# A change to a kernel

A Trainium2 kernel in Tile. Each change is traced through the code before it is run; then its result is given, and at the end why.

## The inputs

From the reference program:

~~~python
D_MODEL = 2048
BATCH = 1
SEQ = 256
DEPTH = 2
HEAD_DIM = 128
N_GROUPS = 4
GROUP_HEADS = (D_MODEL // HEAD_DIM) // N_GROUPS
GROUP_WIDTH = GROUP_HEADS * HEAD_DIM
MIX_WIDTH = N_GROUPS * GROUP_WIDTH
DIFF_HEADS = GROUP_HEADS
DIFF_QK_DIM = HEAD_DIM // 2
CONV_CH = GROUP_WIDTH
CONV_WIDTH = 31
GQA_Q_HEADS = GROUP_HEADS
GQA_KV_HEADS = GROUP_HEADS // 2
NA_HEADS = GROUP_HEADS
NA_KH_MAX = 8
NA_KW = 16
GRID_W = 64
Q_BLOCK = 128
ROPE_THETA = 10000.0
FFN_HIDDEN = ((8 * D_MODEL + 3 * 256 - 1) // (3 * 256)) * 256
EPS = 1e-6
SPLIT_SIZES = (
    DIFF_HEADS * 2 * DIFF_QK_DIM, DIFF_HEADS * 2 * DIFF_QK_DIM, DIFF_HEADS * HEAD_DIM,
    2 * CONV_CH,
    GQA_Q_HEADS * HEAD_DIM, GQA_KV_HEADS * HEAD_DIM, GQA_KV_HEADS * HEAD_DIM,
    NA_HEADS * HEAD_DIM, NA_HEADS * HEAD_DIM, NA_HEADS * HEAD_DIM,
)
IN_COLS = sum(SPLIT_SIZES)
kernel_name = "hybrid_parallel_heads_encoder"
_drawn_inputs = setup_inputs
def setup_inputs(seed: int = 0) -> dict:
    key = jax.random.key(seed)
    ks = jax.random.split(key, 24)
    L, D, F = DEPTH, D_MODEL, FFN_HIDDEN
    f32 = jnp.float32
    def nrm(k, shape, scale):
        return jax.random.normal(k, shape, f32) * scale
    def gain(k, shape):
        return 1.0 + 0.05 * jax.random.normal(k, shape, f32)
    return {
        "x": nrm(ks[0], (BATCH, SEQ, D), 1.0),
        "norm_mix_pre": gain(ks[1], (L, D)),
        "norm_mix_post": gain(ks[2], (L, D)),
        "norm_ffn_pre": gain(ks[3], (L, D)),
        "norm_ffn_post": gain(ks[4], (L, D)),
        "w_in": nrm(ks[5], (L, D, IN_COLS), D ** -0.5),
        "w_out": nrm(ks[6], (L, MIX_WIDTH, D), MIX_WIDTH ** -0.5),
        "diff_lambda": nrm(ks[7], (L, 4, DIFF_QK_DIM), 0.1),
        "diff_subln": gain(ks[8], (L, HEAD_DIM)),
        "conv_dw": nrm(ks[9], (L, CONV_WIDTH, CONV_CH), CONV_WIDTH ** -0.5),
        "conv_dw_b": nrm(ks[10], (L, CONV_CH), 0.02),
        "conv_ln_g": gain(ks[11], (L, CONV_CH)),
        "conv_ln_b": nrm(ks[12], (L, CONV_CH), 0.02),
        "conv_pw": nrm(ks[13], (L, CONV_CH, CONV_CH), CONV_CH ** -0.5),
        "conv_pw_b": nrm(ks[14], (L, CONV_CH), 0.02),
        "gqa_q_norm": gain(ks[15], (L, HEAD_DIM)),
        "gqa_k_norm": gain(ks[16], (L, HEAD_DIM)),
        "na_rpb": nrm(ks[17], (L, NA_HEADS, 2 * NA_KH_MAX - 1, 2 * NA_KW - 1), 0.1),
        "ffn_gate": nrm(ks[18], (L, D, F), D ** -0.5),
        "ffn_up": nrm(ks[19], (L, D, F), D ** -0.5),
        "ffn_down": nrm(ks[20], (L, F, D), F ** -0.5),
    }
def setup_inputs(seed=0):
    import zlib
    import numpy as np
    out = dict(_drawn_inputs(seed))
    spreads = {}
    factors = {'conv_ln_b': 3.811, 'gqa_q_norm': 8.0, 'gqa_k_norm': 8.0, 'na_rpb': 2.898}
    for name, (base, spread) in spreads.items():
        noise = np.random.default_rng([zlib.crc32(name.encode()), seed]).standard_normal(out[name].shape)
        drawn = base * np.exp(spread * noise) if base else spread * noise
        out[name] = __import__('jax').numpy.asarray(drawn.astype(out[name].dtype))
    for name, factor in factors.items():
        out[name] = (out[name] * factor).astype(out[name].dtype)
    return out
~~~

## The kernel

This version passes the check below. Parts that the changes do not touch are left out, as marked.

~~~python
import math
from contextlib import ExitStack
import numpy as np
import concourse.bass as bass
import concourse.tile as tile
from concourse import mybir
from concourse._compat import with_exitstack
from concourse.masks import make_identity
F32 = mybir.dt.float32
F32R = mybir.dt.float32r
AF = mybir.ActivationFunctionType
ALU = mybir.AluOpType
AX = mybir.AxisListType
PSUM = bass.MemoryType.PSUM
DRAM = bass.MemoryType.DRAM
P = 128
L = 2
S = 256
T = S // P
D = 2048
KD = D // P
FF = 5632
NJ = FF // 512
KF = FF // P
EPS = 1e-6
TAPS = 31
PAD = TAPS // 2
GRID = 64
HD = 128
RPB = 15 * 31
SLOTS = 14
NRAW = 3
NSPLIT = 7
RAMP = 3
CONV_LEAD = 1.5
LATENCY = 0.4
LC_AT = 12
STATS_AT = 20
IN_ORDER, OUT_ORDER = "BCADV", "CBAD"
START, FIRST, REGULAR, LAST = [2, 2, 4, 4, 4], [6, 5, 5], [4, 4, 4, 4], [4, 4, 3, 5]
FIRST_X = ((0, 0, 0), (1, 1, 0), (6, 0, 1), (10, 1, 1), (13, 0, 2), (17, 1, 2), (21, 0, 3), (25, 1, 3))
class Unit:
    def __init__(self, phase, pair, k, raw, half):
        self.phase, self.pair, self.k, self.raw, self.half = phase, pair, k, raw, half
        self.hi = self.lo = None
class Raw:
    def __init__(self, k, parts, gain):
        self.k, self.parts, self.gain = k, parts, gain
        self.tile = None
class Step:
    def __init__(self, phase, pair, tok, unit, banks):
        self.phase, self.pair, self.tok, self.unit, self.banks = phase, pair, tok, unit, banks
        self.first = self.last = self.frees = False
        self.pre = []
class Paced:
    def __init__(self, trunk, engine, name):
        self.trunk, self.engine, self.name = trunk, engine, name
    def __getattr__(self, op):
        f = getattr(self.engine, op)
        def issue(*args, **kw):
            sized = args[:2] if op.startswith("reduce") else args[:1] or [kw["out"]]
            n = max(int(np.prod(x.shape[1:])) for x in sized)
            self.trunk.spend(self.name, op, n, args, kw)
            return f(*args, **kw)
        return issue
class Engines:
    def __init__(self, trunk, nc):
        self.tensor = Paced(trunk, nc.tensor, "PE")
        self.vector = Paced(trunk, nc.vector, "DVE")
        self.scalar = Paced(trunk, nc.scalar, "ACT")
        self.gpsimd = Paced(trunk, nc.gpsimd, "Pool")
        self.sync, self.queue = nc.sync, nc.scalar
class Trunk:
    def __init__(self, ctx, tc, a):
        self.tc, self.a = tc, a
        self.nc = Engines(self, tc.nc)
        self.at = {"PE": 0.0, "ACT": 0.0, "DVE": 0.0, "Pool": 0.0}
# ... lines 78 to 80 left out
        pool = lambda name, bufs, **kw: ctx.enter_context(tc.tile_pool(name=name, bufs=bufs, **kw))
# ... lines 82 to 84 left out
        self.tp = pool("temps", 3)
# ... lines 86 to 88 left out
        self.pd = pool("spill", 1, space=DRAM)
        self.open = {"sc": 0, "tp": 0}
        self.gens = []
        self.units, self.raws, self.steps = [], [], []
# ... lines 93 to 98 left out
    def name(self, s):
        self.uid += 1
        return f"{s}_{self.uid}"
    def slot(self, shape, dtype=F32, name="slot"):
        return self.sp.tile([P] + shape, dtype, tag="slot", name=self.name(name))
    def tmp(self, shape, name="tmp", dtype=F32):
        return self.tp.tile([P] + shape, dtype, tag="tmp", name=self.name(name))
    def small(self, n, name="small"):
        return self.tp.tile([P, n], F32, tag="small", bufs=12, name=self.name(name))
    def bank(self, which, shape=(512,)):
        pool = {"sc": self.psc, "tp": self.ptp}[which]
        return pool.tile([P] + list(shape), F32, tag=which, name=self.name(which))
    def claim(self, which, n=1):
        limit = 2
        while self.open[which] + n > limit:
            yield
        self.open[which] += n
    def free(self, which, n=1):
        self.open[which] -= n
    def spend(self, engine, op, n, args, kw):
# ... lines 119 to 134 left out
        at = self.at
        at[engine] = max(at[engine], at["PE"], 0.0 if engine == "PE" else self.chain) + cost
        self.chain = max(self.chain, at[engine])
    def mark(self, *key):
        self.made[key] = self.made.get(key, 0) + 1
    def until(self, n, *key):
        while self.made.get(key, 0) < n:
            yield
    def rsqrt(self, out, sums, n, inv):
        nc = self.nc
        m = self.small(n, "ms")
        nc.vector.tensor_scalar(m, sums, inv, EPS, op0=ALU.mult, op1=ALU.add)
        nc.gpsimd.tensor_tensor(out, m, self.mhalf[:, 0:n], op=ALU.pow)
    def split_hi_lo(self, dst, src):
        hi, lo = dst
        self.nc.scalar.activation(hi, src, AF.Copy)
        self.nc.vector.tensor_tensor(lo, src, hi.bitcast(F32), op=ALU.subtract)
    def load(self, r, between):
        r.tile = self.wp.tile([P, 2, 1024], F32, tag="raw", bufs=NRAW, name=self.name("raw"))
# ... lines 154 to 165 left out
    def loads_to(self, n, between=()):
        while self.next_raw < min(n, len(self.raws)):
            self.load(self.raws[self.next_raw], between)
            self.next_raw += 1
    def split_hi(self, u):
        self.chain = 0.0
        u.hi = self.wp.tile([P, 1024], F32R, tag="hi", name=self.name("whi"))
        w, gain = u.raw.tile[:, u.half, :], u.raw.gain
        if gain is None:
            self.nc.scalar.activation(u.hi, w, AF.Copy)
        else:
            self.nc.scalar.activation(u.hi, w, AF.Copy, scale=gain[:, u.k:u.k + 1])
    def split_lo(self, u):
        self.chain = 0.0
        u.lo = self.wp.tile([P, 1024], F32R, tag="lo", name=self.name("wlo"))
        w, gain, hi = u.raw.tile[:, u.half, :], u.raw.gain, u.hi.bitcast(F32)
        if gain is None:
            self.nc.vector.tensor_tensor(u.lo, w, hi, op=ALU.subtract)
        else:
            self.nc.vector.scalar_tensor_tensor(
                u.lo, w, gain[:, u.k:u.k + 1], hi, op0=ALU.mult, op1=ALU.subtract
            )
    def splits_to(self, n, needed):
        n = min(n, len(self.units))
        while self.next_split < n:
            r = self.next_split // 2
            self.loads_to(r + 1)
            self.split_hi(self.units[self.next_split])
            if self.next_split > self.next_lo:
                self.lo_next()
            self.next_split += 1
        while self.next_lo < min(needed + 1, n):
            self.lo_next()
    def lo_next(self):
        self.split_lo(self.units[self.next_lo])
        self.next_lo += 1
        if self.next_lo % 2 == 0:
            self.loads_to(self.next_lo // 2 + NRAW)
    def plan(self, phase, pair, parts, ks, groups, gain):
# ... lines 205 to 213 left out
        at = 0
        for g in groups:
            one_by_one = gain is None and pair == 1 and at + g == len(units)
            for tok in range(T):
                for banks in ((0,), (1,)) if one_by_one else ((0, 1),):
                    for i in range(at, at + g):
                        s = Step(phase, pair, tok, units[i], banks)
                        s.first, s.last = i == 0, i + 1 == len(units)
                        s.frees = tok == T - 1 and 1 in banks
                        self.steps.append(s)
            at += g
    def lhs(self, phase, k, tok):
        kind, l = phase
        c = k // 4
        if kind in ("in", "gu"):
            t, key = self.xT[c], ("x", phase, c, tok)
        elif kind == "out":
            t, key = self.mixT[c], ("mix", l, c)
        else:
            t, key = self.hT[c], ("h", l, c, tok)
        if key not in self.made:
            return None
        return [t[:, i, k % 4, tok * P:(tok + 1) * P] for i in range(2)]
    def products(self, s):
        nc = self.nc
        if s.first:
            for b in range(2):
                self.acc[s.phase, s.pair, s.tok, b] = self.pacc.tile(
# ... lines 242 to 244 left out
        xh, xl = self.lhs(s.phase, u.k, s.tok)
        banks = [self.acc[s.phase, s.pair, s.tok, b] for b in range(2)]
        for b in s.banks:
            cs = slice(b * 512, (b + 1) * 512)
            nc.tensor.matmul(banks[b], xh, u.hi[:, cs], start=s.first, stop=False)
            nc.tensor.matmul(banks[b], xh, u.lo[:, cs], start=False, stop=False)
        for b in s.banks:
            nc.tensor.matmul(banks[b], xl, u.hi[:, b * 512:(b + 1) * 512], start=False, stop=s.last)
    def spawn(self, g):
        self.gens.append([g, 0.0])
    def tick(self):
# ... lines 256 to 268 left out
    def wait(self):
        self.at["PE"] += 0.2
        self.tick()
        self.fill()
    def fill(self):
        if self.conv_work and self.at["DVE"] < self.at["PE"] + CONV_LEAD:
            if next(self.conv_work, self) is self:
                self.conv_work = None
    def run(self):
        used = 0
        for i, s in enumerate(self.steps):
            for f in s.pre:
                f()
            self.fill()
            self.tick()
            self.splits_to(min(used + NSPLIT, i + RAMP), s.unit.index)
            self.fill()
            while self.lhs(s.phase, s.unit.k, s.tok) is None:
# ... lines 287 to 289 left out
            if s.last:
                self.done(s.phase, s.pair, s.tok, s.banks)
        while self.gens:
            self.wait()
    def constants(self):
        nc, a, c = self.nc, self.a, self.cp
        self.ident = c.tile([P, P], F32, name="ident")
        make_identity(nc, self.ident)
        self.mhalf = c.tile([P, 8], F32, name="mhalf")
        nc.vector.memset(self.mhalf, -0.5)
        gains = c.tile([P, 2, L, KD], F32, name="gains")
        nc.queue.dma_start(gains, a["gains"])
        self.gpre = {n: [gains[:, i, l] for l in range(L)] for i, n in enumerate(("in", "gu"))}
        self.rstd = c.tile([P, T], F32, name="rstd")
        self.ssx = c.tile([P, T, 4], F32, name="ssx")
        self.ssm = c.tile([P, T, 4], F32, name="ssm")
    def tables(self):
        t = self.cp.tile([P, 832], F32, name="tables")
        self.nc.sync.dma_start(t, self.a["tables"])
        at = 0
        self.rope = {}
        for n, w in (("cos_a", 64), ("sin_a", 64), ("cos_c", HD), ("sin_c", HD)):
            self.rope[n] = t[:, at:at + T * w].rearrange("p (t w) -> p t w", t=T)
            at += T * w
        self.window = t[:, at:at + GRID]
    def lambdas(self):
        nc, c = self.nc, self.cp
        both = self.slot([2048], F32, "lambda")
        n = L * 2 * 64
        nc.sync.dma_start(both[:, 0:2 * n],
                          self.a["diff_lambda"].rearrange("l a d -> (l a d)").partition_broadcast(P))
        lp = both[:, 0:2 * n].rearrange("p (l a b d) -> p l a b d", l=L, a=2, b=2)
        pr = both[:, 2 * n:3 * n].rearrange("p (l a d) -> p l a d", l=L, a=2)
        sm = self.small(2 * L, "lsum").rearrange("p (l a) -> p l a", l=L)
        self.neg_lam = c.tile([P, L], F32, name="neg_lam")
        yield
        yield
        for l in range(L):
            nc.vector.tensor_tensor(pr[:, l], lp[:, l, :, 0, :], lp[:, l, :, 1, :], op=ALU.mult)
        nc.vector.reduce_sum(sm, pr, axis=AX.X)
        yield
        nc.scalar.activation(sm, sm, AF.Exp)
        yield
        for l in range(L):
            nc.vector.scalar_tensor_tensor(
                self.neg_lam[:, l:l + 1], sm[:, l, 1:2], self.lam_init(l), sm[:, l, 0:1],
                op0=ALU.subtract, op1=ALU.subtract,
            )
    @staticmethod
    def lam_init(l):
        return 0.8 - 0.6 * math.exp(-0.3 * l)
    def square_sum(self, src, out, n=(512,), bias=0.0):
        junk = self.tp.tile([P] + list(n), mybir.dt.bfloat16, tag="junk", bufs=1, name=self.name("junk"))
        self.nc.scalar.activation(junk, src, AF.Square, bias=bias, accum_out=out)
    def transpose_x(self, phase, tok, c):
        nc = self.nc
        yield from self.claim("tp")
        if tok == 0:
            self.xT[c] = self.slot([2, 4, S], F32R, "xT")
        b = self.bank("tp", (4, P))
        for i in range(4):
            k = 4 * c + i
            nc.tensor.transpose(b[:, i], self.x[tok][:, k * P:(k + 1) * P], self.ident)
        dst = [self.xT[c][:, i, :, tok * P:(tok + 1) * P] for i in range(2)]
        self.split_hi_lo(dst, b)
        self.mark("x", phase, c, tok)
        yield
        self.free("tp")
    def x_stats(self, tok):
        for c in range(4):
            self.square_sum(self.x[tok][:, c * 512:(c + 1) * 512], self.ssx[:, tok, c:c + 1])
    def x_rstd(self, phase, tok):
        m = self.small(1, "xs")
        self.nc.vector.reduce_sum(m, self.ssx[:, tok], axis=AX.X)
        self.rsqrt(self.rstd[:, tok:tok + 1], m, 1, 1.0 / D)
        self.mark("rstd", phase, tok)
    def start(self):
        for tok in range(T):
            self.x[tok] = self.slot([D], F32, "x")
        self.load_x(0, 0, 1)
        self.loads_to(1, [lambda: self.load_x(1, 0, 1)])
        self.loads_to(2)
        for tok in range(T):
            self.load_x(tok, 1, 1)
        self.loads_to(3)
        for tok in range(T):
            self.load_x(tok, 2, 2)
    def load_x(self, tok, c, n):
        rows, cs = slice(tok * P, (tok + 1) * P), slice(c * 512, (c + n) * 512)
        self.nc.sync.dma_start(self.x[tok][:, cs], self.a["x"][rows, cs])
    def first_x(self):
        def stats(tok):
            self.x_stats(tok)
            yield
            self.x_rstd(("in", 0), tok)
        for at, tok, c in FIRST_X:
            self.steps[at].pre.append(lambda tok=tok, c=c: self.spawn(self.transpose_x(("in", 0), tok, c)))
        for tok in range(T):
            self.steps[STATS_AT + 2 * tok].pre.append(lambda tok=tok: self.spawn(stats(tok)))
    def squares(self, phase, pair, tok, b):
        at = 2 * pair + b
        self.square_sum(self.acc[phase, pair, tok, b], self.ssm[:, tok, at:at + 1])
    def gained(self, phase, pair, tok, b):
        if (phase, pair) not in self.mg:
            self.mg[phase, pair] = self.slot([T, 1024], F32, "mg")
        cs = slice(pair * 1024 + b * 512, pair * 1024 + (b + 1) * 512)
        self.nc.vector.tensor_tensor(self.mg[phase, pair][:, tok, b * 512:(b + 1) * 512],
                                     self.acc[phase, pair, tok, b], self.gpost[:, cs], op=ALU.mult)
    def post_banks(self, phase, pair, tok, banks):
        for b in banks:
            self.squares(phase, pair, tok, b)
            self.gained(phase, pair, tok, banks[-1] - b + banks[0])
        yield
    def post(self, phase, tok, last):
# ... lines 404 to 409 left out
        def new_x(c):
            cs = slice(c * 512, (c + 1) * 512)
            nc.vector.scalar_tensor_tensor(
                self.x[tok][:, cs], self.mg[phase, c // 2][:, tok, (c % 2) * 512:(c % 2 + 1) * 512], r,
                self.x[tok][:, cs], op0=ALU.mult, op1=ALU.add,
            )
        rows = slice(tok * P, (tok + 1) * P)
        if last:
            for c in range(4):
                new_x(c)
                nc.sync.dma_start(self.a["out"][rows, c * 512:(c + 1) * 512],
                                  self.x[tok][:, c * 512:(c + 1) * 512])
            return
        yield
        new_x(0)
        new_x(1)
        then = ("gu", phase[1]) if phase[0] == "out" else ("in", phase[1] + 1)
        for c in range(4):
            yield
            self.spawn(self.transpose_x(then, tok, c))
            if c + 2 < 4:
                new_x(c + 2)
        self.x_stats(tok)
        nc.sync.dma_start(self.xd[rows, :], self.x[tok])
        yield
        self.x_rstd(then, tok)
    def ffn_half(self, phase, j, tok):
# ... lines 437 to 447 left out
        if tok == 0:
            self.hd[j] = self.pd.tile([S, 512], F32, name=self.name("h_blocks"))
        nc.sync.dma_start(self.hd[j][tok * P:(tok + 1) * P, :], b.rearrange("p q m -> p (q m)"))
        if tok == T - 1:
            for _ in range(4):
                yield
            yield from self.turned(phase[1], j)
    def turned(self, l, j):
        t = self.tp.tile([P, 8, P], F32, tag="ht", bufs=1, name=self.name("ht"))
        for q in range(4):
            src = self.hd[j][:, q * P:(q + 1) * P].rearrange("(t p) m -> p t m", p=32)
            self.nc.sync.dma_start(t[32 * q:32 * q + 32], src)
        for _ in range(6):
            yield
        self.hT[j] = self.slot([2, 4, S], F32R, "hT")
        dst = [self.hT[j][:, i].rearrange("p k (t n) -> p k t n", t=8) for i in range(2)]
        self.split_hi_lo(dst, t.rearrange("p t (k n) -> p k t n", k=4))
        for tok in range(T):
            self.mark("h", l, j, tok)
    def layer_consts(self, l):
# ... lines 468 to 471 left out
        at = 0
        def part(n, shape):
            nonlocal at
            w = int(np.prod(shape))
            t = lc[:, at:at + w]
            at += w
            if len(shape) > 1:
                names = "abc"[:len(shape)]
                t = t.rearrange(f"p ({' '.join(names)}) -> p {' '.join(names)}", **dict(zip(names, shape)))
            v[n] = t
            return t
        for n in ("gqa_q_norm", "gqa_k_norm", "diff_subln"):
            part(n, (HD,))
        nc.sync.dma_start(lc[:, 0:at], a["heads"][l].partition_broadcast(P))
        first = at
        part("dw", (4, TAPS))
        for n in ("conv_dw_b", "conv_ln_g", "conv_ln_b", "conv_pw_b"):
            part(n, (4,))
        nc.sync.dma_start(lc[:, first:at], a["conv"][l])
        yield
        yield
        nc.vector.tensor_scalar(part("subln", (HD,)), v["diff_subln"], 1.0 - self.lam_init(l), None,
                                op0=ALU.mult)
        for n in ("q", "k"):
# ... lines 496 to 502 left out
            for h in range(2):
                for t in range(T):
                    nc.vector.tensor_tensor(o4[:, t, :, h], s4[:, t, :, h], gv[:, :, 1 - h], op=ALU.mult)
    def load_bias(self, l):
        nc = self.nc
        rpb = self.a["na_rpb_rev"]
        self.bias = self.slot([4, T, 4, GRID], F32, "bias")
        for qrow in range(4):
            t, half = divmod(qrow, 2)
            for h in range(4):
                src = bass.AP(
                    tensor=rpb.tensor,
                    offset=rpb.offset + (l * 4 + h) * RPB + (7 - qrow) * 31 - 48,
                    ap=[[1, GRID], [31, 4], [1, GRID]],
                )
                nc.sync.dma_start(self.bias[half * GRID:(half + 1) * GRID, h, t], src)
    def mask_bias(self):
        nc = self.nc
        b = self.bias.rearrange("p h t r w -> p (h t r) w")
        nc.vector.tensor_tensor(b, b, self.window.unsqueeze(1).to_broadcast([P, 32, GRID]), op=ALU.min)
    def glu(self, phase, pair, tok):
        nc = self.nc
# ... lines 525 to 534 left out
        yield
        yield from self.claim("tp")
        b = self.bank("tp", (4, P))
        for c in range(4):
            nc.tensor.transpose(b[:, c], u[:, c * P:(c + 1) * P], self.ident)
        yield
        nc.scalar.activation(self.uT[:, :, PAD + tok * P:PAD + (tok + 1) * P], b, AF.Copy)
        yield
        self.free("tp")
        self.mark("u", phase)
        if tok == T - 1:
# ... lines 546 to 548 left out
    def conv(self):
        nc, v = self.nc, self.v
        work = self.slot([2, 4, S], F32, "conv")
        acc, aux = work[:, 0], work[:, 1]
        self.conv_work = self.taps(acc)
        while self.conv_work:
            yield
        yield
        pw = self.slot([4, 512], F32, "pw")
        nc.sync.dma_start(pw, self.a["conv_pw"][self.l].rearrange("(c p) n -> p c n", p=P))
        for t in range(T):
            ts = slice(t * P, (t + 1) * P)
            self.spawn(self.conv_norm(t, acc[:, :, ts], aux[:, :, ts]))
            yield
            yield
        yield from self.until(T, "conv", self.l)
        self.mixT[1] = self.slot([2, 4, S], F32R, "mixB")
        for o in range(4):
            yield from self.claim("tp")
            b = self.bank("tp", (S,))
            for c in range(4):
                nc.tensor.matmul(b, pw[:, c, o * P:(o + 1) * P], aux[:, c], start=c == 0, stop=c == 3)
            yield
            hi, lo = self.mixT[1][:, 0, o], self.mixT[1][:, 1, o]
# ... lines 573 to 575 left out
            yield
            self.free("tp")
        self.mark("mix", self.l, 1)
    def taps(self, acc):
        nc, v = self.nc, self.v
        self.chain = 0.0
        for j in range(TAPS):
            for c in range(4):
                src, w = self.uT[:, c, j:j + S], v["dw"][:, c, j:j + 1]
                if j == 0:
                    nc.vector.tensor_scalar(acc[:, c], src, w, v["conv_dw_b"][:, c:c + 1],
                                            op0=ALU.mult, op1=ALU.add)
                else:
                    nc.vector.scalar_tensor_tensor(acc[:, c], src, w, acc[:, c],
                                                   op0=ALU.mult, op1=ALU.add)
                if self.at["DVE"] >= self.at["PE"] + CONV_LEAD:
                    yield
                    self.chain = 0.0
    def conv_norm(self, t, y, dst):
        nc, v = self.nc, self.v
        yield from self.claim("tp")
        b = self.bank("tp", (4, P))
        for c in range(4):
            nc.tensor.transpose(b[:, c], y[:, c], self.ident)
        yield
        mu, ss, rs = self.small(1, "mu"), self.small(1, "ss"), self.small(1, "rs")
        nc.scalar.activation(y, b, AF.Copy, accum_out=mu)
        yield
        self.free("tp")
        nc.vector.tensor_scalar(mu, mu, -1.0 / 512, None, op0=ALU.mult)
        self.square_sum(y, ss, bias=mu, n=(4, P))
# ... lines 607 to 610 left out
        yield
        yield from self.claim("tp")
        b = self.bank("tp", (4, P))
        for c in range(4):
            nc.tensor.transpose(b[:, c], y[:, c], self.ident)
        yield
        for c in range(4):
            nc.scalar.activation(dst[:, c], b[:, c], AF.Silu, scale=v["conv_ln_g"][:, c:c + 1],
                                 bias=v["conv_ln_b"][:, c:c + 1])
        yield
        self.free("tp")
        self.mark("conv", self.l)
    def rope_a(self, phase, pair, tok):
        nc = self.nc
        if tok == 0:
            self.rotA = self.slot([T, 2, 512], F32, "rotA")
        for b in range(2):
            nc.scalar.activation(self.rotA[:, tok, b], self.acc[phase, pair, tok, b], AF.Copy,
                                 scale=self.rstd[:, tok:tok + 1])
        yield
        cos = self.rope["cos_a"][:, tok].unsqueeze(1).to_broadcast([P, 8, 64])
        sin = self.rope["sin_a"][:, tok]
        for b in range(2):
            x = self.rotA[:, tok, b].rearrange("p (n w) -> p n w", w=64)
            t = self.tmp([8, 64], "rope")
            for h in range(2):
                o, i = slice(h * 32, h * 32 + 32), slice(32 - h * 32, 64 - h * 32)
                nc.vector.tensor_tensor(t[:, :, o], x[:, :, i],
                                        sin[:, o].unsqueeze(1).to_broadcast([P, 8, 32]), op=ALU.mult)
            yield
            nc.vector.tensor_tensor(x, x, cos, op=ALU.mult)
            nc.vector.tensor_tensor(x, x, t, op=ALU.add)
            yield
        self.mark("a", phase)
        if tok == T - 1:
            yield from self.until(T, "a", phase)
            yield from self.attn_a()
    def heads_transposed(self, dst, src, n):
        nc = self.nc
        for tok in range(T):
            yield from self.claim("tp")
            b = self.bank("tp", (4, P))
            for h in range(n):
                nc.tensor.transpose(b[:, h], src(tok)[:, h * P:(h + 1) * P], self.ident)
            yield
            nc.scalar.activation(dst[:, 0:n, tok * P:(tok + 1) * P], b[:, 0:n], AF.Copy)
            yield
            self.free("tp")
    def exps(self, p, src, nm, sm, scale):
        for t in range(T):
            self.nc.scalar.activation(p[:, t], src[:, t], AF.Exp, bias=nm[:, t:t + 1], scale=scale,
                                      accum_out=sm[:, t:t + 1])
    def probs_transposed(self, p, dst):
        nc = self.nc
        yield from self.claim("tp")
        b = self.bank("tp", (T, S))
        for t in range(T):
            for c in range(T):
                nc.tensor.transpose(b[:, c, t * P:(t + 1) * P], p[:, t, c * P:(c + 1) * P], self.ident)
        yield
        nc.scalar.activation(dst, b, AF.Copy)
        yield
        self.free("tp")
    def attn_a(self):
        qk = self.slot([2, 4, S], F32, "qkA")
        for i in range(2):
            yield from self.heads_transposed(qk[:, i], lambda t: self.rotA[:, t, i], 4)
        self.ptA = self.slot([4, T, S], F32, "ptA")
        work = self.slot([2, 2, T, S], F32, "workA")
        for h in range(4):
            yield from self.until(h - 1, "done_a", self.l)
            self.spawn(self.head_a(h, qk, work[:, h % 2]))
            yield
    def head_a(self, h, qk, p):
        nc = self.nc
        yield from self.claim("sc", 2)
        banks = [self.bank("sc", (T, S)) for _ in range(2)]
        for t in range(T):
            for m in range(2):
                rows = slice(m * 64, (m + 1) * 64)
                nc.tensor.matmul(banks[m][:, t], qk[rows, 0, h, t * P:(t + 1) * P], qk[rows, 1, h],
                                 start=True, stop=True)
        yield
        mx, sm = self.small(4, "mx"), self.small(4, "sm")
        for m in range(2):
            nc.vector.reduce_max(mx[:, 2 * m:2 * m + 2], banks[m], axis=AX.X)
        nc.vector.tensor_scalar(mx, mx, -0.125, None, op0=ALU.mult)
        for m in range(2):
            self.exps(p[:, m], banks[m], mx[:, 2 * m:2 * m + 2], sm[:, 2 * m:2 * m + 2], 0.125)
        yield
        self.free("sc", 2)
        nc.vector.reciprocal(sm, sm)
        nc.vector.tensor_scalar(sm[:, 2:4], sm[:, 2:4], self.neg_lam[:, self.l:self.l + 1], None,
                                op0=ALU.mult)
        for t in range(T):
            nc.scalar.activation(p[:, 1, t], p[:, 1, t], AF.Copy, scale=sm[:, 2 + t:3 + t])
        yield
        for t in range(T):
            nc.vector.scalar_tensor_tensor(p[:, 0, t], p[:, 0, t], sm[:, t:t + 1], p[:, 1, t],
                                           op0=ALU.mult, op1=ALU.add)
        yield
        yield from self.probs_transposed(p[:, 0], self.ptA[:, h])
        self.mark("done_a", self.l)
    def norm_c(self, phase, pair, tok):
        nc, v = self.nc, self.v
        if tok == 0:
            self.rotC = self.slot([T, 1024], F32, "rotC")
        for b in range(2):
            nc.scalar.activation(self.rotC[:, tok, b * 512:(b + 1) * 512], self.acc[phase, pair, tok, b], AF.Copy,
                                 scale=self.rstd[:, tok:tok + 1])
        yield
        x = self.rotC[:, tok, 0:768].rearrange("p (h w) -> p h w", w=HD)
        ss, f = self.small(6, "ss"), self.small(6, "f")
        for h in range(6):
            self.square_sum(x[:, h], ss[:, h:h + 1], (HD,))
        yield
        self.rsqrt(f, ss, 6, 1.0 / HD)
        yield
        for n, at, heads in (("q", 0, 4), ("k", 4, 2)):
            xn, t = x[:, at:at + heads], self.tmp([heads, HD], "rope")
            fh = f[:, at:at + heads].unsqueeze(2).to_broadcast([P, heads, HD])
            nc.vector.tensor_tensor(xn, xn, fh, op=ALU.mult)
            yield
            x5 = xn.rearrange("p h (b e w) -> p h b e w", b=2, e=2)
            t5 = t.rearrange("p h (b e w) -> p h b e w", b=2, e=2)
            s4 = v[f"sin_{n}"][:, tok].rearrange("p (b e w) -> p b e w", b=2, e=2)
            for e in range(2):
                sin = s4[:, :, e].unsqueeze(1).to_broadcast([P, heads, 2, 32])
                nc.vector.tensor_tensor(t5[:, :, :, e], x5[:, :, :, 1 - e], sin, op=ALU.mult)
            yield
            cos = v[f"cos_{n}"][:, tok].unsqueeze(1).to_broadcast([P, heads, HD])
            nc.vector.tensor_tensor(xn, xn, cos, op=ALU.mult)
            nc.vector.tensor_tensor(xn, xn, t, op=ALU.add)
            yield
        self.mark("c", phase)
        if tok == T - 1:
            yield from self.until(T, "c", phase)
            yield from self.attn_c()
    def attn_c(self):
        qk = self.slot([6, S], F32, "qkC")
        yield from self.heads_transposed(qk[:, 0:4], lambda t: self.rotC[:, t, 0:512], 4)
        yield from self.heads_transposed(qk[:, 4:6], lambda t: self.rotC[:, t, 512:768], 2)
        self.mixT[2] = self.slot([2, 4, S], F32R, "mixC")
        work = self.slot([2, 2, T, S], F32, "workC")
        for h in range(4):
            yield from self.until(h - 1, "mix_c", self.l)
            self.spawn(self.head_c(h, qk, work[:, h % 2]))
            yield
    def softmax(self, p, src, scale):
        nc = self.nc
        mx, sm = self.small(T, "mx"), self.small(T, "sm")
        nc.vector.reduce_max(mx, src, axis=AX.X)
        nc.vector.tensor_scalar(mx, mx, -scale, None, op0=ALU.mult)
        self.exps(p, src, mx, sm, scale)
        yield
        nc.vector.reciprocal(sm, sm)
        for t in range(T):
            nc.scalar.activation(p[:, t], p[:, t], AF.Copy, scale=sm[:, t:t + 1])
    def values(self, dst, h, v, pt):
        nc = self.nc
        yield from self.claim("tp")
        b = self.bank("tp", (S,))
        for c in range(T):
            nc.tensor.matmul(b, v(c), pt[:, c], start=c == 0, stop=c == T - 1)
        yield
        self.split_hi_lo([dst[:, i, h] for i in range(2)], b)
        yield
        self.free("tp")
    def head_c(self, h, qk, work):
        nc = self.nc
        yield from self.claim("sc")
        b = self.bank("sc", (T, S))
        for t in range(T):
            nc.tensor.matmul(b[:, t], qk[:, h, t * P:(t + 1) * P], qk[:, 4 + h // 2], start=True, stop=True)
        yield
        p, pt = work[:, 0], work[:, 1]
        sx = self.softmax(p, b, HD ** -0.5)
        next(sx)
        yield
        self.free("sc")
        yield from sx
        yield
        yield from self.probs_transposed(p, pt)
        yield
        at = 768 + (h // 2) * HD
        yield from self.values(self.mixT[2], h, lambda c: self.rotC[:, c, at:at + HD], pt)
        self.mark("mix_c", self.l)
        if self.made["mix_c", self.l] == 4:
            self.mark("mix", self.l, 2)
    def evac_d(self, phase, pair, tok):
        nc = self.nc
        if tok == 0:
            self.rotD = self.slot([T, 2, 512], F32, "rotD")
        for b in range(2):
            nc.scalar.activation(self.rotD[:, tok, b], self.acc[phase, pair, tok, b], AF.Copy,
                                 scale=self.rstd[:, tok:tok + 1])
        self.mark("d", phase)
        if tok == T - 1:
            yield from self.until(T, "d", phase)
            yield
            yield from self.attn_d()
    def attn_d(self):
        qk = self.slot([2, 4, S], F32, "qkD")
        for i in range(2):
            yield from self.heads_transposed(qk[:, i], lambda t: self.rotD[:, t, i], 4)
        self.ptD = self.slot([4, T, S], F32, "ptD")
        work = self.slot([2, 2, T, S], F32, "workD")
        for h in range(4):
            yield from self.until(h - 1, "done_d", self.l)
            self.spawn(self.head_d(h, qk, work[:, h % 2]))
            yield
    def head_d(self, h, qk, work):
        nc = self.nc
        yield from self.claim("sc")
        b = self.bank("sc", (T, S))
        for t in range(T):
            nc.tensor.matmul(b[:, t], qk[:, 0, h, t * P:(t + 1) * P], qk[:, 1, h], start=True, stop=True)
        yield
        s, p = work[:, 0], work[:, 1]
        bias = self.bias[:, h].rearrange("p t r w -> p (t r) w")[:, :, ::-1]
        nc.vector.scalar_tensor_tensor(
            s.rearrange("p t (r w) -> p (t r) w", w=GRID), b.rearrange("p t (r w) -> p (t r) w", w=GRID),
            HD ** -0.5, bias, op0=ALU.mult, op1=ALU.add,
        )
        yield
        self.free("sc")
        yield from self.softmax(p, s, 1.0)
        yield
        yield from self.probs_transposed(p, self.ptD[:, h])
        self.mark("done_d", self.l)
    def evac_v(self, phase, pair, tok):
        nc = self.nc
        if tok == 0:
            self.vAD = self.slot([T, 2, 512], F32, "vAD")
        for b in range(2):
            nc.scalar.activation(self.vAD[:, tok, b], self.acc[phase, pair, tok, b], AF.Copy,
                                 scale=self.rstd[:, tok:tok + 1])
        self.mark("v", phase)
        if tok == T - 1:
            yield from self.until(T, "v", phase)
            self.spawn(self.out_d())
            self.spawn(self.out_a())
        yield
    def out_d(self):
        yield from self.until(1, "done_d", self.l)
        self.mixT[3] = self.slot([2, 4, S], F32R, "mixD")
        for h in range(4):
            yield from self.until(h + 1, "done_d", self.l)
            yield from self.values(self.mixT[3], h, lambda c: self.vAD[:, c, 1, h * HD:(h + 1) * HD],
                                   self.ptD[:, h])
        self.mark("mix", self.l, 3)
    def out_a(self):
# ... lines 863 to 865 left out
        for t in range(T):
            yield from self.claim("sc")
            b = self.bank("sc", (4, HD))
            for h in range(4):
                for c in range(T):
                    nc.tensor.matmul(b[:, h], self.ptA[:, h, c, t * P:(t + 1) * P],
                                     self.vAD[:, c, 0, h * HD:(h + 1) * HD], start=c == 0, stop=c == T - 1)
            yield
# ... lines 874 to 881 left out
            yield
            self.free("sc")
            yield
            yield from self.claim("tp")
            b = self.bank("tp", (4, P))
            for h in range(4):
                nc.tensor.transpose(b[:, h], o[:, h], self.ident)
            yield
            self.split_hi_lo([self.mixT[0][:, i, :, t * P:(t + 1) * P] for i in range(2)], b)
            yield
            self.free("tp")
        self.mark("mix", self.l, 0)
    def with_rstd(self, phase, tok, g):
        yield from self.until(1, "rstd", phase, tok)
        yield from g
    def done(self, phase, pair, tok, banks):
        kind, l = phase
        if kind == "in":
            after = {"A": self.rope_a, "B": self.glu, "C": self.norm_c, "D": self.evac_d, "V": self.evac_v}
            self.spawn(self.with_rstd(phase, tok, after[IN_ORDER[pair]](phase, pair, tok)))
        elif kind == "gu":
            self.spawn(self.with_rstd(phase, tok, self.ffn_half(phase, pair, tok)))
        elif banks == (1,):
            self.spawn(self.post(phase, tok, kind == "down" and l == L - 1))
        else:
            self.spawn(self.post_banks(phase, pair, tok, banks))
    def build(self):
        nc, a = self.nc, self.a
        self.mixT, self.hT, self.hd, self.mg = [None] * 4, [None] * NJ, [None] * NJ, {}
        self.xd = self.pd.tile([S, D], F32, name="x_spill")
        self.constants()
        for l in range(L):
            w = a["w_in"][l]
            parts = {"A": [(w[:, 0:1024], 1024)], "B": [(w[:, 1536:2560], 1024)],
                     "C": [(w[:, 2560:3584], 1024)], "D": [(w[:, 3584:4608], 1024)],
                     "V": [(w[:, 1024:1536], 512), (w[:, 4608:5120], 512)]}
            n0 = len(self.steps)
            for i, g in enumerate(IN_ORDER):
                self.plan(("in", l), i, parts[g], list(range(KD)), (FIRST if l else START) if i == 0 else REGULAR,
                          self.gpre["in"][l])
            self.steps[n0 + LC_AT].pre += [lambda l=l: self.spawn(self.layer_consts(l))]
            if l == 0:
                self.steps[n0 + 8].pre += [self.tables]
                self.steps[n0 + 44].pre += [lambda: self.spawn(self.lambdas())]
            self.steps[n0 + 108].pre += [lambda l=l: self.load_bias(l)]
            self.steps[n0 + 120].pre += [self.mask_bias]
            w = a["w_out"][l]
            n0 = len(self.steps)
            order = [4 * "ABCD".index(g) + i for g in OUT_ORDER for i in range(4)]
            for i in range(2):
                self.plan(("out", l), i, [(w[:, i * 1024:(i + 1) * 1024], 1024)],
                          order if i == 0 else list(range(KD)), REGULAR if i == 0 else LAST, None)
            self.steps[n0 + 2].pre += [lambda l=l: self.load_post("norm_mix_post", l)]
            self.steps[n0 + 36].pre += [lambda l=l: self.reload_x(a["x"] if l == 0 else self.xd)]
            n0 = len(self.steps)
            for j in range(NJ):
                cs = slice(j * 512, (j + 1) * 512)
                self.plan(("gu", l), j, [(a["ffn_gate"][l][:, cs], 512), (a["ffn_up"][l][:, cs], 512)],
                          list(range(KD)), FIRST if j == 0 else REGULAR, self.gpre["gu"][l])
            w = a["ffn_down"][l]
            n0 = len(self.steps)
            for i in range(2):
                self.plan(("down", l), i, [(w[:, i * 1024:(i + 1) * 1024], 1024)], list(range(KF)),
                          REGULAR[:1] * 7 + REGULAR if i == 0 else REGULAR[:1] * 7 + LAST, None)
            self.steps[n0 + 40].pre += [lambda l=l: self.load_post("norm_ffn_post", l)]
            self.steps[n0 + 140].pre += [lambda: self.reload_x(self.xd)]
        self.start()
        self.first_x()
        self.run()
    def load_post(self, n, l):
        self.gpost = self.slot([D], F32, "gpost")
        self.nc.sync.dma_start(self.gpost, self.a[n][l].partition_broadcast(P))
    def reload_x(self, src):
        for tok in range(T):
            self.x[tok] = self.slot([D], F32, "x")
            self.nc.sync.dma_start(self.x[tok], src[tok * P:(tok + 1) * P, :])
@with_exitstack
def trunk_kernel(ctx: ExitStack, tc: tile.TileContext, a):
    t = Trunk(ctx, tc, a)
    with tc.manual_schedule():
        t.build()
def shape_tables():
    f = np.float32
    def angles(pos, d):
        inv = np.power(f(10000.0), -np.arange(0, d, 2, dtype=f) / f(d)).astype(f)
        return (pos.astype(f)[:, None] * inv[None, :]).astype(f)
    def table(ang):
        c, s = np.cos(ang.astype(np.float64)), np.sin(ang.astype(np.float64))
        return np.concatenate([c, c], 1).astype(f), np.concatenate([-s, s], 1).astype(f)
    t = np.arange(S)
    rows, cols = table(angles(t // GRID, 64)), table(angles(t % GRID, 64))
    tables = [*table(angles(t, 64)), *(np.concatenate([r, c], 1) for r, c in zip(rows, cols))]
    q = np.arange(P) % GRID
    k = np.arange(GRID)[::-1]
    first = np.clip(q - 8, 0, GRID - 16)[:, None]
    inside = (k[None, :] >= first) & (k[None, :] < first + 16)
    window = np.where(inside, np.finfo(f).max, f(-1e30)).astype(f)
    return np.concatenate(
        [x.reshape(T, P, -1).transpose(1, 0, 2).reshape(P, -1) for x in tables] + [window], 1
    )
def by_partition(x, n):
    return x.reshape(*x.shape[:-1], n, P).swapaxes(-1, -2)
def kernel(**inputs):
    import concourse.bacc as _bacc
# ... lines 986 to 999 left out
    for n, v in arrays.items():
        fed[f"in_{n}_dram"] = v
        aps[n] = nc.dram_tensor(f"in_{n}_dram", v.shape, mybir.dt.from_np(v.dtype), kind="ExternalInput").ap()
    aps["out"] = nc.dram_tensor("out_0_dram", (S, D), F32, kind="ExternalOutput").ap()
    with tile.TileContext(nc) as tc:
        trunk_kernel(tc, aps)
    r = _run(nc, [fed], core_ids=[0])
    return r.results[0]["out_0_dram"].reshape(1, S, D)
~~~

## The check

Each version is built for the chip and then run in the instruction-level simulator with its race detector on. The run must end, and the outputs must be finite and agree with the reference within bounds. A version can fail by a data race, a semaphore race, a deadlock, NaN or inf, wrong values, a read of memory that it has not written, or a refusal by the build. The simulator fills memory that was never written with NaN and refuses most reads of bytes that still belong to an earlier tile. Tile gives a tile its slot at its first write; tiles of one tag take their slots in the order in which the code first writes them, while other ready work may be reordered; a deadlock over slots is found when the kernel is built. The race detector takes semaphore waits and drains, with what follows from them, as order. Queue order serves between TensorE's matmuls and transposes, except in the row-tile case below; on another engine it does not order a compute instruction's write after an earlier compute instruction's read, whatever the distance. It also counts as data races, when nothing orders them, two engines on one PSUM bank and 32-partition quadrant, reads included; two matmuls from different row tiles of one tiling mode into one bank and quadrant; and two Pool instructions in which different Q7 cores both read or both write the same 16 partitions, the cores being counted from each operand's start partition. A wait on an engine's compute instruction covers its earlier compute instructions. Most reads of SBUF or PSUM bytes last written under another tensor's name are refused, padding included.

## Change 1, to the kernel above

~~~diff
--- before.py
+++ after.py
@@ -645,17 +645,32 @@
         if tok == T - 1:
             yield from self.until(T, "a", phase)
             yield from self.attn_a()
-    def heads_transposed(self, dst, src, n):
-        nc = self.nc
+    def crossed(self, srcs, n, name, dst):
+        w = n * P
+        hd = self.pd.tile([S, w], F32, name=self.name(name))
+        qk = self.slot([2048], F32, name)
         for tok in range(T):
-            yield from self.claim("tp")
-            b = self.bank("tp", (4, P))
-            for h in range(n):
-                nc.tensor.transpose(b[:, h], src(tok)[:, h * P:(h + 1) * P], self.ident)
-            yield
-            nc.scalar.activation(dst[:, 0:n, tok * P:(tok + 1) * P], b[:, 0:n], AF.Copy)
-            yield
-            self.free("tp")
+            bt = qk[:, tok * 1024:tok * 1024 + w]
+            for h0 in range(0, n, 4):
+                m = min(4, n - h0)
+                out = bt.rearrange("p (q k n) -> p k q n", q=4, k=n)[:, h0:h0 + m]
+                src = srcs(tok, h0, m).rearrange("p (k q n) -> p k q n", k=m, q=4)
+                self.nc.vector.transpose(out, src)
+            yield
+            self.nc.sync.dma_start(hd[tok * P:(tok + 1) * P, :], bt)
+        for _ in range(3):
+            yield
+        qk = qk[:, 0:8 * n * 32].rearrange("p (t k n) -> p t k n", t=8, k=n)
+        for q in range(4):
+            src = hd[:, q * n * 32:(q + 1) * n * 32].rearrange("(t p) m -> p t m", p=32)
+            self.nc.sync.dma_start(qk[32 * q:32 * q + 32].rearrange("p t k n -> p t (k n)"), src)
+        for _ in range(3):
+            yield
+        for h, (out, m) in enumerate(dst):
+            q = qk[:, :, h * m:(h + 1) * m].rearrange("p t h n -> p h t n")
+            self.nc.scalar.activation(out.rearrange("p h (t n) -> p h t n", t=8), q, AF.Copy)
+        yield
+        return qk
     def exps(self, p, src, nm, sm, scale):
         for t in range(T):
             self.nc.scalar.activation(p[:, t], src[:, t], AF.Exp, bias=nm[:, t:t + 1], scale=scale,
@@ -672,23 +687,22 @@
         yield
         self.free("tp")
     def attn_a(self):
-        qk = self.slot([2, 4, S], F32, "qkA")
-        for i in range(2):
-            yield from self.heads_transposed(qk[:, i], lambda t: self.rotA[:, t, i], 4)
+        q = self.rotA[:, 0].rearrange("p b (h s) -> p (b h) s", h=2)
+        qk = yield from self.crossed(lambda t, h, n: self.rotA[:, t, h // 4], 8, "qkA", [(q, 4)])
         self.ptA = self.slot([4, T, S], F32, "ptA")
         work = self.slot([2, 2, T, S], F32, "workA")
         for h in range(4):
             yield from self.until(h - 1, "done_a", self.l)
-            self.spawn(self.head_a(h, qk, work[:, h % 2]))
-            yield
-    def head_a(self, h, qk, p):
+            self.spawn(self.head_a(h, q[:, h], qk[:, :, 4 + h], work[:, h % 2]))
+            yield
+    def head_a(self, h, q, k, p):
         nc = self.nc
         yield from self.claim("sc", 2)
         banks = [self.bank("sc", (T, S)) for _ in range(2)]
         for t in range(T):
             for m in range(2):
                 rows = slice(m * 64, (m + 1) * 64)
-                nc.tensor.matmul(banks[m][:, t], qk[rows, 0, h, t * P:(t + 1) * P], qk[rows, 1, h],
+                nc.tensor.matmul(banks[m][:, t], q[rows, t * P:(t + 1) * P], k[rows],
                                  start=True, stop=True)
         yield
         mx, sm = self.small(4, "mx"), self.small(4, "sm")
@@ -747,14 +761,13 @@
             yield from self.until(T, "c", phase)
             yield from self.attn_c()
     def attn_c(self):
-        qk = self.slot([6, S], F32, "qkC")
-        yield from self.heads_transposed(qk[:, 0:4], lambda t: self.rotC[:, t, 0:512], 4)
-        yield from self.heads_transposed(qk[:, 4:6], lambda t: self.rotC[:, t, 512:768], 2)
+        q = [self.rotC[:, t, 0:512].rearrange("p (h s) -> p h s", h=2) for t in range(T)]
+        qk = yield from self.crossed(lambda t, h, n: self.rotC[:, t, h * P:(h + n) * P], 6, "qkC", [(x, 2) for x in q])
         self.mixT[2] = self.slot([2, 4, S], F32R, "mixC")
         work = self.slot([2, 2, T, S], F32, "workC")
         for h in range(4):
             yield from self.until(h - 1, "mix_c", self.l)
-            self.spawn(self.head_c(h, qk, work[:, h % 2]))
+            self.spawn(self.head_c(h, q[h // 2][:, h % 2], qk[:, :, 4 + h // 2], work[:, h % 2]))
             yield
     def softmax(self, p, src, scale):
         nc = self.nc
@@ -776,12 +789,12 @@
         self.split_hi_lo([dst[:, i, h] for i in range(2)], b)
         yield
         self.free("tp")
-    def head_c(self, h, qk, work):
+    def head_c(self, h, q, k, work):
         nc = self.nc
         yield from self.claim("sc")
         b = self.bank("sc", (T, S))
         for t in range(T):
-            nc.tensor.matmul(b[:, t], qk[:, h, t * P:(t + 1) * P], qk[:, 4 + h // 2], start=True, stop=True)
+            nc.tensor.matmul(b[:, t], q[:, t * P:(t + 1) * P], k, start=True, stop=True)
         yield
         p, pt = work[:, 0], work[:, 1]
         sx = self.softmax(p, b, HD ** -0.5)
@@ -810,21 +823,20 @@
             yield
             yield from self.attn_d()
     def attn_d(self):
-        qk = self.slot([2, 4, S], F32, "qkD")
-        for i in range(2):
-            yield from self.heads_transposed(qk[:, i], lambda t: self.rotD[:, t, i], 4)
+        q = self.rotD[:, 0].rearrange("p b (h s) -> p (b h) s", h=2)
+        qk = yield from self.crossed(lambda t, h, n: self.rotD[:, t, h // 4], 8, "qkD", [(q, 4)])
         self.ptD = self.slot([4, T, S], F32, "ptD")
         work = self.slot([2, 2, T, S], F32, "workD")
         for h in range(4):
             yield from self.until(h - 1, "done_d", self.l)
-            self.spawn(self.head_d(h, qk, work[:, h % 2]))
-            yield
-    def head_d(self, h, qk, work):
+            self.spawn(self.head_d(h, q[:, h], qk[:, :, 4 + h], work[:, h % 2]))
+            yield
+    def head_d(self, h, q, k, work):
         nc = self.nc
         yield from self.claim("sc")
         b = self.bank("sc", (T, S))
         for t in range(T):
-            nc.tensor.matmul(b[:, t], qk[:, 0, h, t * P:(t + 1) * P], qk[:, 1, h], start=True, stop=True)
+            nc.tensor.matmul(b[:, t], q[:, t * P:(t + 1) * P], k, start=True, stop=True)
         yield
         s, p = work[:, 0], work[:, 1]
         bias = self.bias[:, h].rearrange("p t r w -> p (t r) w")[:, :, ::-1]
~~~

### Trace

1. The hunks in order.
- `heads_transposed` (PSUM tag `tp`, PE transposes, ACT copies) becomes `crossed`. It adds a DRAM tile `hd` [256, n*128] in `self.pd`, one `slot` tile `qk` [2048], DVE block transposes, stores and four loads on `sync`, and ACT copies of the q heads into given views.
- `attn_a` and `head_a`: q lives in `rotA[:, 0]`, k is a strided view `qk[:, :, 4 + h]`.
- `attn_c` and `head_c`: q lives in `rotC[:, t, 0:512]`, with two heads per t; k is `qk[:, :, 4 + h // 2]`, n=6.
- `attn_d` and `head_d`: the same as A, with `rotD[:, 0]`.

2. Block transposes, n=8. For tok=0, `bt = qk[:, 0:1024]`; for tok=1, columns 1024..2047. With h0=0, `out` is `(q k n) -> k q n`, q=4, k=8, n=32, cut to heads 0..3: [128,4,4,32], strides 32, 256, 1. `src` is `rotA[:, tok, 0]`, 512 columns as (4,4,32). With h0=4, `src` is `rotA[:, tok, 1]`, heads 4..7. The Trainium skill limits the DVE transpose to independent 32×32 blocks. Thus partition 32a+i, column 256q+32k+j holds token 128tok+32a+j, feature 32q+i, head k. Both operands are fp32 in SBUF with three free dims, and both span all 128 partitions.

3. Spill and reload. `hd[tok*P:(tok+1)*P, :]` takes those rows. The load for q=0 reads columns 0..255, rows 32t+p, into partitions 0..31, row t of 8, 256 wide. For q=3 it reads columns 768..1023 into partitions 96..127. The result is `qk[32q+p, t, k, n]` = feature 32q+p, token 32t+n, head k: the transposed head in token order. Partitions move only through dim 0 on the SBUF side, as the DMA rule requires.

4. n=6. `w`=768; tok=1 uses columns 1024..1791. The trips are h0=0 with m=4 and h0=4 with m=2, where `src` is `rotC[:, t, 512:768]` as (2,4,32) and `out` is heads 4:6. Loads read `hd[:, 192q:192(q+1)]` into `qk[:, 0:1536]` as (8,6,32). Every byte of `hd` is written by the two stores, and all 1536 columns are filled by four loads. Columns 768..1023 had no earlier writer, but only the loaded view reads them.

5. In-place reuse of `qk`: can a load overwrite `bt` before its store has read it? The first load needs rows 0..255 of `hd`, hence both stores complete. Queue order on `sync` would not give that. `hd` and `qk` are both Tile tiles, so the RAW on `hd` and the WAR on `qk` become semaphore waits. `turned` uses the same DRAM shape of dependence.

6. Copies into `rotA[:, 0]`. The view `p b (h s) -> p (b h) s` has strides 512 and 256, so it merges to [128,4,256]. The ACT write follows, by `qk`, loads that follow both stores, which follow all four DVE transposes of `rotA`. `until(T, "a", phase)` places both tokens' rope before `crossed`. Nothing later reads `rotA` as untransposed data: `out_a` takes V from `vAD`. The name of the bytes stays `rotA`.

7. Copies for C: `enumerate(dst)` gives h=0, `qk[:, :, 0:2]` into `rotC[:, 0, 0:512]`, and h=1, `qk[:, :, 2:4]` into `rotC[:, 1, 0:512]`. `q[h // 2][:, h % 2]` then selects heads 0,1,2,3 correctly. V sits at 768..1023 and stays untouched for `values`. K heads 4 and 5 come from `qk`; `4 + h // 2` matches the old map.

8. Matmuls. Stationary `q[:, t*P:(t+1)*P]` is a contiguous [128,128]. Moving `k` is [128,8,32], strides n*32 and 1, 256 elements against a 256-wide output `b[:, t]`. Is the differing rank refused? The ISA gives an operand several step/count pairs, and the element counts agree; the Trainium skill does not say what the builder asks about rank. This stays a modest open risk. In `head_a`, `k[rows]` and `q[rows, ...]` both start at partition 0 or 64, and m picks a separate bank, so row tiles still never share one.

9. PSUM accounting. The removed block claimed and freed `tp` in pairs, and `crossed` claims none, so `open["tp"]` stays balanced. `probs_transposed` and the scores keep their claims.

10. Slots: `rotA` and `rotD` now live until the last head's matmul, one more slot each, out of `SLOTS = 14`. Could the order of first writes exceed it? A rough count where `ptA` and `workA` are first written: xT 4, conv 1 to 3, mixC 1, bias 1, and A's rotA, qkA, ptA, workA 4. That is 11 to 13, plus 3 if C's heads still hold rotC, qkC and workC. `crossed` has 9 yields against the old 8, so relative timing of C and A hardly moves. C finishes its pair 32 steps before A. The pacing lines of `tick` and `spend` and parts of `conv` are left out, so the overlap cannot be settled exactly.

11. Slots at D, `lc` apart: xT 4, mixB 1, mixC 1, bias 1, ptA 1, and rotD, qkD, ptD, workD 4 give 12 when A's heads are done. A still running adds rotA, qkA and workA. D's `qkD` starts about 30 steps after A's, while A's four heads with short chains plausibly take about 20. At V's end, the xT tiles retire chunk by chunk, so vAD, gpost, mixD and mixA have room.

12. DRAM tiles: `self.pd` has bufs=1 and each `hd` carries a unique `self.name(name)`. Passing code keeps `x_spill` and successive `h_blocks` in that pool the same way.

13. Generators: `return qk` reaches the caller by `yield from`. The `for q in range(4)` and later `q =` names are local to `crossed`, so the callers' `q` is unaffected. Each DVE or ACT call passes its output first, as `Paced.issue` needs.

14. Weighing. Layout, index maps, ordering and naming all close. The riskiest new access is the ACT write over `rotA[:, 0]`, closed by the chain transposes → stores → loads → copy. What remains is the longer life of `rotA` and `rotD` under 14 slots, a deadlock if C or conv run late, and the rank of the moving operand. The forecast is a pass, with a slot deadlock as the leading alternative.

Verdict before the run: it passes the check (chance of passing: 70 in 100).

### Result

The version deadlocked.

~~~text
DeadlockException: Deadlock detected!
Tile workA_270_1625 (needed by I-1701, InstActivation from kernel.py::64) is waiting for a slot of tag 'slot' of pool 'slots' (bufs=14); all of that tag's slots are held by bias_238_1399, conv_101_582, lc_42_268, mixC_221_1320, qkA_242_1440, rotA_201_1198, rotC_132_821, rotD_273_1640, uT_82_475, workC_222_1321, xT_31_199, xT_43_277, xT_60_379, xT_6_108.
Tile raw_289_1727 (needed by I-1728, InstDMACopy from kernel.py::164) is waiting for a slot of tag 'raw' of pool 'weights' (bufs=3); all of that tag's slots are held by raw_259_1559, raw_264_1587, raw_280_1678.
Tile sc_292_1752 (needed by I-1754, InstMatmult from kernel.py::64) is waiting for a slot of tag 'sc' of pool 'scores' (bufs=2); all of that tag's slots are held by sc_276_1668, sc_277_1669.
If the tiles on a line above must be live at the same time, raise bufs= for their tag or give some of them another tag.
  line 1016, in kernel: with tile.TileContext(nc) as tc:
~~~

## Trying a fix

Step 10 named this fault. `workA_270_1625` needs a fifteenth `slot`: its 14 holders include `rotA_201_1198`, now storing q, beside `rotC_132_821`, `workC_222_1321` and `rotD_273_1640`. The repair needs q outside `slot`, in `turned`'s idle `ht` buffer, and heads spawned in order: C, A, D.

~~~diff
--- before.py
+++ after.py
@@ -688,6 +688,7 @@
         self.free("tp")
     def attn_a(self):
-        q = self.rotA[:, 0].rearrange("p b (h s) -> p (b h) s", h=2)
+        q = self.tp.tile([P, 4, S], F32, tag="ht", bufs=1, name=self.name("qA"))
         qk = yield from self.crossed(lambda t, h, n: self.rotA[:, t, h // 4], 8, "qkA", [(q, 4)])
+        yield from self.until(4, "mix_c", self.l)
         self.ptA = self.slot([4, T, S], F32, "ptA")
         work = self.slot([2, 2, T, S], F32, "workA")
@@ -824,5 +825,6 @@
             yield from self.attn_d()
     def attn_d(self):
-        q = self.rotD[:, 0].rearrange("p b (h s) -> p (b h) s", h=2)
+        yield from self.until(4, "done_a", self.l)
+        q = self.tp.tile([P, 4, S], F32, tag="ht", bufs=1, name=self.name("qD"))
         qk = yield from self.crossed(lambda t, h, n: self.rotD[:, t, h // 4], 8, "qkD", [(q, 4)])
         self.ptD = self.slot([4, T, S], F32, "ptD")
~~~

At `workA`, `rotA`, `rotC` and `workC` have ended, so 11 of the listed holders remain and it is the twelfth. `ht` already has 1024 fp32 columns, exactly four heads of 256, so no space is added; D takes it only after A's heads are issued. The waits form no cycle. Later starts shift D into V or the output projection, where conv and `vAD` may crowd slots, and values remain untested. A pass is likely. Chance of passing: 77 in 100.

The patched version passed the check.

The run confirms that the patched version builds, with right values in the check; it was not run on a chip. The patch cures the fault for the check and keeps `crossed`. It gives up the overlap of C's heads with A's, and of A's with D's crossing. "The repair needs" is too strong for the write that failed: of the listed holders, `ht` alone leaves 13, and the waits alone leave 12, so workA would be the fourteenth or the thirteenth. No run tested the buffer and the waits apart. The wait in `attn_d` has a second use, since it puts qD's first write to the single `ht` buffer behind the last score matmul of A in the code.

## Why change 1 failed

By the check's text, Tile gives a tile its slot at its first write; when all of the tag's slots are held, as in the message, a later tile waits until a holder's last use ends. Before the change, A's rotated heads were last read by the transposes in `heads_transposed`, so their slot could be reused before `head_a` first wrote its work tile. Storing q there moved the last read to the final score matmul of A, behind that write.

On a chip. The build stops while the instructions are being ordered, so no program exists and nothing reaches a chip.

The trace in hindsight. Step 10 named the longer life of rotA and even "plus 3 if C's heads still hold rotC, qkC and workC", which makes 14 to 16 and so can exceed 14, then leaned on "relative timing of C and A hardly moves" and left the overlap unsettled. Unchanged timing does not help when one more tile is live.

Its count was also loose. It included ptA, whose first write in `probs_transposed` comes after workA's, and allowed "conv 1 to 3" without fixing lc, uT and conv as three holders. It left out rotD, whose first write in `evac_d` waits for no head of A. Step 11 gave 12 for D when "A's heads are done" and added rotA, qkA and workA for "A still running", which makes 15, then relied on an estimate that A's heads finish first; the message shows rotD placed before workA's first write.

The holders in the message are 11 without C's remainder and rotD, 13 with rotC and workC, and 14 with rotD, which puts workA over the limit. The printed lines alone do not fix that overlap, since parts of `tick` and `spend` are left out, but a list by first write and last reader shows that nothing in the printed code rules it out. Step 8's doubt about the rank of `k` falls: the patched version keeps that view. Step 14 did rank the slot deadlock as the leading alternative.

To carry over. When a change moves a pool tile's last reader later, as by storing a result in it, recount the shared tag at each later first write, with that tile live to its new last reader and tiles of neighbouring phases included. If the count can pass `bufs`, ask whether some holder's last read can still come before the write that waits. If one can, the write only waits; if none can, it is a deadlock. Unchanged relative timing does not answer that question.
